# A change to a kernel

A Trainium2 kernel in Tile. Each change is traced through the code before it is run; then its result is given, and at the end why.

## The reference

~~~python
import numpy as np
def setup_inputs():
    m, k, n = 2048, 2048, 2048
    return {
        "a": np.random.randn(m, k).astype(np.float32),
        "b": np.random.randn(k, n).astype(np.float32),
        "gamma": np.random.randn(n).astype(np.float32),
        "eps": np.float32(1e-5),
    }
def reference(a: np.ndarray, b: np.ndarray, gamma: np.ndarray, eps: np.float32) -> np.ndarray:
    x = np.matmul(a, b)
    rms = np.sqrt(np.mean(x ** 2, axis=-1, keepdims=True) + eps)
    return (gamma * x / rms).astype(np.float32)
import numpy as _np_drawn
_drawn = setup_inputs
def setup_inputs():
    _np_drawn.random.seed(86419146)
    return _drawn()
~~~

## The kernel

This version passes the check below.

~~~python
from contextlib import ExitStack
import concourse.bass as bass
import concourse.tile as tile
from concourse import bass_utils, mybir
from concourse._compat import with_exitstack
from concourse.masks import make_identity
FP32 = mybir.dt.float32
BF16 = mybir.dt.bfloat16
FP16 = mybir.dt.float16
I32 = mybir.dt.int32
ACTF = mybir.ActivationFunctionType
ALU = mybir.AluOpType
@with_exitstack
def kernel_body(
    ctx: ExitStack,
    tc: tile.TileContext,
    a: bass.AP,
    b: bass.AP,
    gamma: bass.AP,
    eps: float,
    out: bass.AP,
):
    nc = tc.nc
    P = 128
    M, K = a.shape
    _, N = b.shape
    KT = K // P
    KP = KT // 2
    W2 = 2 * P
    MB = M // P
    CH = 512
    NCH = N // CH
    HALF = N // 2
    HB = 4
    NG = MB // 2
    G0 = HB // 2
    PAIR = G0 - 1
    G2 = G0 + 2
    KQ = KP // 2
    ctx.enter_context(tc.manual_schedule())
    consts = ctx.enter_context(tc.tile_pool(name="consts", bufs=1))
    a_pool = ctx.enter_context(tc.tile_pool(name="a_pool", bufs=2))
    sq_pool = ctx.enter_context(tc.tile_pool(name="sq_pool", bufs=1))
    stat_pool = ctx.enter_context(tc.tile_pool(name="stat_pool", bufs=4))
    msq_pool = ctx.enter_context(tc.tile_pool(name="msq_pool", bufs=8))
    psum = ctx.enter_context(tc.tile_pool(name="psum", bufs=1, space=bass.MemoryType.PSUM))
    inv_sqrt_n = 1.0 / float(N) ** 0.5
    tbank = psum.tile([P, CH], FP32, name="tbank")
    acc = [psum.tile([P, CH], FP32, name=f"acc_{n}") for n in range(7)]
    early = consts.tile([P, 6 * 2048], BF16, name="early")
    head_at = consts.tile([P, KT, HB, P], BF16, name="head_at")
    head_flat = head_at.rearrange("p t r m -> p (t r m)")
    raw = [[consts.tile([P, 2, HALF], BF16, name=f"b_{j}_{kp}") for kp in range(KP)]
           for j in range(2)]
    t_left = consts.tile([P, 3, KP, CH], BF16, name="t_left")
    t_right = early.rearrange("p (s k n) -> p s k n", s=3, k=KP)
    sums = [t_left, t_right]
    a0f = early[:, 0:2048].bitcast(FP32).rearrange("p (r k) -> p r k", r=HB)
    NAH = 6
    ah_slot = [early[:, 6144 + s * 1024:6144 + (s + 1) * 1024].rearrange("p (r k) -> p r k", r=HB)
               for s in range(NAH)]
    at_even = consts.tile([P, 2, KT, P], FP16, name="at_even")
    at_odd = head_flat.bitcast(FP16)[:, 0:2 * K].rearrange("p (b t m) -> p b t m", b=2, t=KT)
    x_slot = [consts.tile([P, HALF], FP32, name=f"x_{n}") for n in range(8)]
    gamma_sb = consts.tile([P, N], FP32, name="gamma_sb")
    a16_first = consts.tile([P, K], FP16, name="a16_first")
    a16_slot = {HB: x_slot[2 * HB - 1].bitcast(FP16), HB + 1: a16_first}
    t_two = {2: a16_first.bitcast(BF16), 3: head_flat[:, 2 * K:3 * K], 4: head_flat[:, 3 * K:4 * K]}
    t_two = {s: t.rearrange("p (k n) -> p k n", k=KQ) for s, t in t_two.items()}
    y_two = x_slot[5].bitcast(FP16).rearrange("p (s k m) -> p s k m", s=4, k=KQ)
    a16_half = consts.tile([P, HALF], FP16, name="a16_half")
    s_sum = {s: consts.tile([P, KP, P], FP16, name=f"s_{s}") for s in (2, 3, 4)}
    def at(mb):
        return (at_even, at_odd)[(mb // 2) % 2][:, mb % 2]
    def copy_on(engine):
        return nc.scalar.copy if engine == "A" else nc.vector.tensor_copy
    def add(out, in0, in1, op=ALU.add):
        nc.vector.tensor_tensor(out=out, in0=in0, in1=in1, op=op)
    for h, queue in enumerate((nc.sync, nc.scalar)):
        queue.dma_start(out=a0f[:, 2 * h:2 * h + 2, :],
                        in_=a[2 * h * P:(2 * h + 2) * P, 0:W2].rearrange("(r p) k -> p r k", p=P))
    def ah(kp):
        return ah_slot[(kp - 1) % NAH]
    def load_b(j, kp):
        for t in range(2):
            lo = kp * W2 + t * P
            nc.gpsimd.dma_start(out=raw[j][kp][:, t, :],
                                in_=b[lo:lo + P, j * HALF:(j + 1) * HALF])
    def load_head(kp):
        nc.gpsimd.dma_start(
            out=ah(kp),
            in_=a[0:HB * P, kp * W2:(kp + 1) * W2].rearrange("(r p) k -> p r k", p=P))
        load_b(0, kp)
    a32 = {}
    def load_half(mb, h):
        if h == 0:
            a32[mb] = a_pool.tile([P, K], FP32, name="a32")
        nc.gpsimd.dma_start(out=a32[mb][:, h * HALF:(h + 1) * HALF],
                            in_=a[mb * P:(mb + 1) * P, h * HALF:(h + 1) * HALF])
    def load_block(mb):
        if mb == HB + 4:
            a32[mb] = head_flat[:, 2 * K:].bitcast(FP32)
        else:
            a32[mb] = a_pool.tile([P, K], FP32, name="a32")
        nc.gpsimd.dma_start(out=a32[mb], in_=a[mb * P:(mb + 1) * P, :])
    def load_gamma(j):
        half = slice(j * HALF, (j + 1) * HALF)
        nc.gpsimd.dma_start(out=gamma_sb[:, half], in_=gamma[half].partition_broadcast(P))
    pace = consts.tile([P, 1], FP32, name="pace")
    def wait_for(src):
        nc.gpsimd.tensor_copy(out=pace, in_=src)
    load_b(0, 0)
    identity_f = t_left[:, 2, KP - 1, 0:2 * P].bitcast(FP32)
    make_identity(nc, identity_f)
    for kp in range(1, 4):
        load_head(kp)
    warm = sq_pool.tile([P, 2 * CH], BF16, name="sq")
    nc.vector.memset(warm, 0.0)
    nc.vector.memset(pace, 1.0)
    nc.scalar.activation(out=pace, in_=pace, func=ACTF.Sqrt)
    identity = consts.tile([P, P], BF16, name="identity")
    nc.vector.tensor_copy(out=identity, in_=identity_f)
    identity_h = consts.tile([P, P], FP16, name="identity_h")
    nc.vector.tensor_copy(out=identity_h, in_=identity_f)
    def busy(times):
        for _ in range(times):
            nc.tensor.matmul(acc[0], warm[:, 0:P], warm[:, 0:CH], start=True, stop=True)
    busy(8)
    def transpose_first():
        bank = [tbank, acc[6]]
        view = [b.rearrange("p (r m) -> p r m", r=HB) for b in bank]
        for t in range(2):
            for r in range(HB):
                nc.tensor.matmul(view[t][:, r, :], a0f[:, r, t * P:(t + 1) * P], identity_f,
                                 is_transpose=True, start=(r == 0), stop=(r == HB - 1))
        for t, copy in enumerate((nc.vector.tensor_copy, nc.scalar.copy)):
            for h in range(2):
                copy(out=head_at[:, t, 2 * h:2 * h + 2, :], in_=view[t][:, 2 * h:2 * h + 2, :])
    def transpose_head(kp):
        view = tbank.bitcast(BF16).rearrange("p (t r m) -> p t r m", t=2, r=HB)
        for t in range(2):
            for r in range(HB):
                nc.tensor.matmul(
                    view[:, t, r, :], ah(kp)[:, r, t * P:(t + 1) * P], identity,
                    is_transpose=True,
                    start=(t == 0 and r == 0), stop=(t == 1 and r == HB - 1),
                )
        nc.vector.tensor_copy(out=head_at[:, 2 * kp:2 * kp + 2, :, :], in_=view)
    a16 = {}
    def transpose_half(mb, h, bank):
        view = bank.bitcast(FP16).rearrange("p (g m) -> p g m", m=P)
        for n in range(8):
            kt = h * 8 + n
            nc.tensor.matmul(
                view[:, n, :], a16[mb][:, kt * P:(kt + 1) * P], identity_h,
                is_transpose=True, start=(n == 0), stop=(n == 7),
            )
        return view
    def take_transposed(mb, h, view, copy):
        copy(out=at(mb)[:, h * 8:(h + 1) * 8, :], in_=view)
    msq = {}
    n_sq = {}
    def new_msq(mb):
        msq[mb] = msq_pool.tile([P, NCH + 1], FP32, name="msq")
        n_sq[mb] = 1
    for mb in range(HB):
        new_msq(mb)
        nc.gpsimd.memset(msq[mb][:, 0:1], float(eps))
    norm = {}
    factor = {}
    def row_norm(mb):
        n2 = stat_pool.tile([P, 2], FP32, name="n2")
        for h in range(2):
            junk = sq_pool.tile([P, 2 * CH], BF16, name="sq")
            nc.scalar.activation(out=junk, in_=a32[mb][:, h * HALF:(h + 1) * HALF],
                                 func=ACTF.Square, scale=2.0 ** -8, accum_out=n2[:, h:h + 1])
        norm[mb] = stat_pool.tile([P, 1], FP32, name="norm")
        nc.scalar.activation(out=norm[mb], in_=n2[:, 0:1], func=ACTF.Sqrt, bias=n2[:, 1:2],
                             scale=1.0)
    def row_factor(mb):
        s = stat_pool.tile([P, 1], FP32, name="s")
        nc.vector.tensor_scalar_max(out=s, in0=norm.pop(mb), scalar1=1e-18)
        nc.vector.reciprocal(out=s, in_=s)
        nc.vector.tensor_single_scalar(out=s.bitcast(I32), in_=s.bitcast(I32),
                                       scalar=0x7F800000, op=ALU.bitwise_and)
        new_msq(mb)
        nc.vector.tensor_scalar(out=msq[mb][:, 0:1], in0=s, scalar1=s, scalar2=float(eps),
                                op0=ALU.mult, op1=ALU.mult)
        factor[mb] = s
    def row_apply(mb):
        a16[mb] = a16_slot[mb]
        nc.vector.tensor_scalar_mul(out=a16[mb], in0=a32.pop(mb), scalar1=factor.pop(mb))
    def prepare(mb):
        row_factor(mb)
        src, f = a32.pop(mb), factor.pop(mb)
        for h, dst in enumerate((a16_half, src.bitcast(FP16)[:, 0:HALF])):
            nc.vector.tensor_scalar_mul(out=dst, in0=src[:, h * HALF:(h + 1) * HALF], scalar1=f)
            nc.sync.dma_start_transpose(at(mb)[:, h * KP:(h + 1) * KP, :], dst)
    x_half = {}
    slot_of = {(r, h): r + HB * h for r in range(HB) for h in range(2)}
    for n, slots in enumerate(((0, 4, 1, 5), (2, 6, 3, 7), (0, 4, 1, 6), (7, 3, 2, 4),
                               (6, 1, 0, 3), (4, 2, 7, 1))):
        for m, slot in enumerate(slots):
            slot_of[HB + 2 * n + m % 2, m // 2] = slot
    def x_tile(mb, h):
        if (mb, h) not in x_half:
            x_half[mb, h] = x_slot[slot_of[mb, h]]
        return x_half[mb, h]
    def x_chunk(mb, c):
        return x_tile(mb, c // 2)[:, (c % 2) * CH:(c % 2 + 1) * CH]
    def square_of(mb, src):
        c = n_sq[mb]
        n_sq[mb] += 1
        sq = sq_pool.tile([P, 2 * CH], BF16, name="sq")
        nc.scalar.activation(out=sq[:, 0:src.shape[-1]], in_=src, func=ACTF.Square,
                             scale=inv_sqrt_n, accum_out=msq[mb][:, c:c + 1])
    def square_half(mb, h):
        square_of(mb, x_tile(mb, h))
    pre_of = {}
    rms_of = {}
    def take_pre(mb):
        pre_of[mb] = stat_pool.tile([P, 1], FP32, name="pre")
        add(pre_of[mb], msq[mb][:, 0:1], msq[mb][:, 1:2])
    def root(last, part):
        rms = stat_pool.tile([P, 1], FP32, name="rms")
        nc.scalar.activation(out=rms, in_=last, func=ACTF.Sqrt, bias=part, scale=1.0)
        return rms
    def inverse(rms):
        r = stat_pool.tile([P, 1], FP32, name="r")
        nc.vector.reciprocal(out=r, in_=rms)
        return r
    def square_right(mb):
        square_half(mb, 1)
        rms_of[mb] = root(msq[mb][:, 2:3], pre_of.pop(mb))
    def rows(mb, lo, hi):
        return out[mb * P:(mb + 1) * P, lo:hi]
    inverse_of = {}
    def finish(mb, order=(0, 1)):
        if mb not in inverse_of:
            inverse_of[mb] = inverse(rms_of.pop(mb))
        for h in order:
            x = x_half.pop((mb, h))
            nc.vector.scalar_tensor_tensor(
                out=x, in0=x, scalar=inverse_of[mb], in1=gamma_sb[:, h * HALF:(h + 1) * HALF],
                op0=ALU.mult, op1=ALU.mult)
            nc.sync.dma_start(out=rows(mb, h * HALF, (h + 1) * HALF), in_=x)
    def quarter(g, r, c):
        if g < G0:
            return head_at[:, c::2, 2 * g + r, :]
        return at(2 * g + r)[:, c::2, :]
    def sum_of(g, s):
        if s == 1:
            return quarter(g, 1, 0)
        return s_sum[s].bitcast(BF16) if g < G0 else s_sum[s]
    def a_sums(g, which, chained=True):
        a11, a12, a21, a22 = (quarter(g, r, c) for r in range(2) for c in range(2))
        terms = {3: (a22, sum_of(g, 2), ALU.subtract) if chained else (a11, a21, ALU.subtract),
                 1: (a21, a22, ALU.add),
                 2: (sum_of(g, 1), a11, ALU.subtract), 4: (a12, sum_of(g, 2), ALU.subtract)}
        for s in which:
            x, y, op = terms[s]
            nc.vector.tensor_tensor(out=sum_of(g, s), in0=x, in1=y, op=op)
    def b_quarter(j, kp, r, c):
        return raw[j][kp][:, r, c * CH:(c + 1) * CH]
    def b_diff(j, kp):
        add(sums[j][:, 1, kp, :], b_quarter(j, kp, 1, 1), b_quarter(j, kp, 0, 1), ALU.subtract)
    def b_rest(j, kp):
        b11, t1, b21, b22 = (b_quarter(j, kp, r, c) for r in range(2) for c in range(2))
        t2, t4 = sums[j][:, 0, kp, :], sums[j][:, 2, kp, :]
        add(t1, t1, b11, ALU.subtract)
        add(t2, b22, t1, ALU.subtract)
        add(t4, b21, t2, ALU.subtract)
    def product_matmul(g, j, m, bank, kp, start):
        lhsT = {1: lambda: quarter(g, 0, 0), 2: lambda: quarter(g, 0, 1),
                3: lambda: sum_of(g, 4), 4: lambda: quarter(g, 1, 1), 5: lambda: sum_of(g, 1),
                6: lambda: sum_of(g, 2), 7: lambda: sum_of(g, 3)}[m]()
        rhs = {1: lambda: b_quarter(j, kp, 0, 0), 2: lambda: b_quarter(j, kp, 1, 0),
               3: lambda: b_quarter(j, kp, 1, 1), 4: lambda: sums[j][:, 2, kp, :],
               5: lambda: b_quarter(j, kp, 0, 1), 6: lambda: sums[j][:, 0, kp, :],
               7: lambda: sums[j][:, 1, kp, :]}[m]()
        nc.tensor.matmul(bank, lhsT[:, kp, :], rhs, start=(start and kp == 0),
                         stop=(kp == KP - 1), skip_group_check=not start)
    def product(g, j, m, bank, start=True):
        for kp in range(KP):
            product_matmul(g, j, m, bank, kp, start)
    def z_two(h, j, k):
        return b_quarter(j, h * KQ + k, 1, 0)
    def b_two(s):
        for k in range(KQ):
            z11, z12, z21, z22 = (z_two(h, j, k) for h in range(2) for j in range(2))
            out, x, y = {1: (z12, z12, z11), 2: (t_two[2][:, k, :], z22, z12),
                         3: (t_two[3][:, k, :], z22, z12),
                         4: (t_two[4][:, k, :], z21, t_two[2][:, k, :])}[s]
            add(out, x, y, ALU.subtract)
    def a_two(g, r, h):
        return at(2 * (g + r))[:, 1::2, :][:, h * KQ:(h + 1) * KQ, :]
    def a_two_sums(g):
        a11, a12, a21, a22 = (a_two(g, r, h) for r in range(2) for h in range(2))
        y1, y2, y3, y4 = (y_two[:, n] for n in range(4))
        add(y3, a11, a21, ALU.subtract)
        add(y1, a21, a22)
        add(y2, y1, a11, ALU.subtract)
        add(y4, a12, y2, ALU.subtract)
    def step(g, m, bank):
        for k in range(KQ):
            lhsT = {1: lambda: a_two(g, 0, 0), 2: lambda: a_two(g, 0, 1),
                    3: lambda: y_two[:, 3], 4: lambda: a_two(g, 1, 1), 5: lambda: y_two[:, 0],
                    6: lambda: y_two[:, 1], 7: lambda: y_two[:, 2]}[m]()
            rhs = {1: lambda: z_two(0, 0, k), 2: lambda: z_two(1, 0, k), 3: lambda: z_two(1, 1, k),
                   4: lambda: t_two[4][:, k, :], 5: lambda: z_two(0, 1, k),
                   6: lambda: t_two[2][:, k, :], 7: lambda: t_two[3][:, k, :]}[m]()
            nc.tensor.matmul(bank, lhsT[:, k, :], rhs, start=(m in (1, 7) and k == 0),
                             stop=(k == KQ - 1), skip_group_check=m not in (1, 7))
    def head_rhs(c, kt):
        return raw[c // 2][kt // 2][:, kt % 2, (c % 2) * CH:(c % 2 + 1) * CH]
    def head_matmul(bank, r, c, kt):
        nc.tensor.matmul(bank, head_at[:, kt, r, :], head_rhs(c, kt),
                         start=(kt == 0), stop=(kt == KT - 1))
    later = [("b", kp) for kp in range(KP)] + [("a", n) for n in range(4)]
    def load_later(n):
        for _ in range(min(n, len(later))):
            kind, which = later.pop(0)
            load_b(1, which) if kind == "b" else load_half(HB + which // 2, which % 2)
    groups1 = [(r, c) for r in range(HB) for c in range(2)][:-1]
    last1 = (HB - 1, 1)
    banks = dict(zip(groups1, acc))
    def stream(kp, before, when):
        order = [(g, kt) for kt in (2 * kp, 2 * kp + 1) for g in groups1]
        if kp == KP - 1:
            def place(x):
                n, t = groups1.index(x[0]), x[1] % 2
                return (0, t, n) if n < 3 else (1, n, t)
            order.sort(key=place)
        for n, (g, kt) in enumerate(order):
            if n == when:
                for work in before:
                    work()
            head_matmul(banks[g], *g, kt)
    def stream_in_parts(g, kp):
        for t in range(2):
            nc.tensor.matmul(tbank, head_at[:, 2 * kp + t, g[0], :],
                             head_rhs(g[1], 2 * kp + t), start=(t == 0), stop=(t == 1))
        x = x_chunk(*g)
        if kp == 0:
            nc.scalar.copy(out=x, in_=tbank)
        else:
            add(x, tbank, x)
    def evict(groups, engines):
        for g, engine in zip(groups, engines):
            copy_on(engine)(out=x_chunk(*g), in_=banks[g])
    transpose_first()
    busy(4)
    for kp in range(KP):
        if kp + 4 < KP:
            load_head(kp + 4)
        else:
            load_later(1)
        before = [lambda: transpose_head(kp + 1)] if kp + 1 < KP else []
        if kp == KP - 2:
            before.append(lambda: a_sums(PAIR, (3,), False))
        stream(kp, before, len(groups1) + {0: 5, 1: 3}.get(kp, 2))
        if kp == KP - 1:
            evict(groups1, "ADADADA")
        stream_in_parts(last1, kp)
        if kp > 0:
            b_diff(0, kp - 1)
        if 0 < kp < KP - 2:
            b_rest(0, kp - 1)
    load_later(2)
    plain = [(r, c) for r in range(2) for c in (2, 3)]
    banks = dict(zip(plain, acc))
    u2, u4, p7 = acc[4:7]
    def stream_right(kp):
        first, second = ([(g, 2 * kp + t) for g in plain] for t in range(2))
        if kp == 0:
            for both in zip(first, second):
                for g, kt in both:
                    head_matmul(banks[g], *g, kt)
            product_matmul(PAIR, 1, 1, u2, kp, True)
            product_matmul(PAIR, 1, 2, u4, kp, True)
            return
        product_matmul(PAIR, 1, 1, u2, kp, True)
        for g, kt in first:
            head_matmul(banks[g], *g, kt)
        if kp == KP - 1:
            product_matmul(PAIR, 1, 7, p7, kp - 1, True)
        product_matmul(PAIR, 1, 2, u4, kp, True)
        if kp < KP - 1:
            product_matmul(PAIR, 1, 7, p7, kp - 1, True)
        for g, kt in second:
            head_matmul(banks[g], *g, kt)
    for kp in range(KP):
        load_later(1)
        b_diff(1, kp)
        stream_right(kp)
        if kp % 2 == 0:
            square_half(kp // 2, 0)
        if kp > 0:
            b_rest(1, kp - 1)
        if kp == 0:
            b_diff(0, KP - 1)
            b_rest(0, KP - 3)
        if kp == 1:
            b_rest(0, KP - 2)
            b_rest(0, KP - 1)
        if kp in (2, 3, 4):
            a_sums(PAIR, ((1,), (2,), (4,))[kp - 2])
    for j in (1, 0):
        load_gamma(j)
    load_block(HB + 2)
    r2, r3 = HB - 2, HB - 1
    x11, x12, x21, x22 = (x_chunk(r, c) for r in (r2, r3) for c in (2, 3))
    copy_on("A")(out=x11, in_=u2)
    product_matmul(PAIR, 1, 7, p7, KP - 1, True)
    b_rest(1, KP - 1)
    add(x11, u4, x11)
    evict(plain[:1], "A")
    row_norm(HB)
    row_norm(HB + 1)
    product(PAIR, 1, 6, u2, start=False)
    nc.vector.tensor_copy(out=u4, in_=u2)
    row_factor(HB)
    row_apply(HB)
    evict(plain[1:2], "D")
    row_factor(HB + 1)
    row_apply(HB + 1)
    evict(plain[2:3], "A")
    product(PAIR, 1, 3, acc[0])
    product(PAIR, 1, 5, u4, start=False)
    turned = [transpose_half(HB, h, (tbank, acc[1])[h]) for h in range(2)]
    take_transposed(HB, 0, turned[0], nc.scalar.copy)
    take_transposed(HB, 1, turned[1], nc.vector.tensor_copy)
    load_block(HB + 3)
    for r in range(HB):
        take_pre(r)
    square_right(0)
    evict(plain[3:], "A")
    square_right(1)
    def turn(h):
        view = transpose_half(HB + 1, h, (tbank, acc[2])[h])
        take_transposed(HB + 1, h, view, nc.vector.tensor_copy)
    for kp in range(KP):
        if kp == 6:
            turn(0)
        product_matmul(PAIR, 1, 4, u2, kp, False)
    turn(1)
    load_block(HB + 4)
    a_sums(G0, (3, 1, 2), False)
    def pair_ends():
        nc.scalar.copy(out=x22, in_=p7)
        nc.scalar.copy(out=x12, in_=u4)
        add(x21, u2, x22)
        add(x22, x12, x22)
        add(x12, acc[0], x12)
    halves = [(g, j) for g in range(G0, NG) for j in range(2)]
    B1, B2, B3, B7 = (acc[1], acc[0]), acc[3:5], (acc[6], acc[5]), acc[2]
    def chunks(n):
        g, j = halves[n]
        return [x_chunk(2 * g + r, 2 * j + c) for r in range(2) for c in range(2)]
    def do(n, m, copies=True):
        if n >= len(halves) or n < 0:
            return
        g, j = halves[n]
        b1, b2, b3 = B1[n % 2], B2[n % 2], B3[n % 2]
        if g >= G2:
            b1 = b2
        product(g, j, m, {1: b1, 2: b1, 3: b3, 4: b2, 5: b3, 6: b2, 7: B7}[m],
                start=m in (1, 7))
        if m == 1 and g >= G2:
            nc.scalar.copy(out=chunks(n)[0], in_=b2)
        elif m == 1:
            nc.scalar.copy(out=b2, in_=b1)
        elif m == 6:
            nc.scalar.copy(out=b3, in_=b2)
        elif m == 7 and copies:
            nc.scalar.copy(out=chunks(n)[2], in_=B7)
    def take(n, what, engine="A"):
        x11, x12, x21, x22 = chunks(n)
        if what == 11:
            copy_on(engine)(out=x11, in_=B1[n % 2])
        elif what == 12:
            copy_on(engine)(out=x12, in_=B3[n % 2])
        elif what == 22:
            add(x22, B3[n % 2], x21)
        else:
            add(x21, B2[n % 2], x21)
    def load_after(src, mb):
        wait_for(src)
        load_block(mb)
    def first_segment():
        n, g, j = 0, G0, 0
        nxt = 2 * g + 2
        do(n, 1)
        do(n, 7, False)
        finish(0, (1,))
        pair_ends()
        do(n, 2)
        row_norm(nxt)
        a_sums(g, (4,))
        finish(0, (0,))
        do(n, 6)
        do(n + 1, 1)
        prepare(nxt)
        do(n, 5)
        nc.scalar.copy(out=chunks(n)[2], in_=B7)
        take(n, 22)
        row_norm(nxt + 1)
        take(n, 11)
        finish(1)
        do(n, 4)
        take(n, 21)
        prepare(nxt + 1)
        square_half(2 * g + 1, j)
    X2, W2, Y2 = tbank, B1[1], B1[0]
    def first_sums(n):
        return [chunks(m)[0] for m in (n - 2, n - 1, n, n + 1)]
    def segment(n):
        g, j = halves[n]
        ra, rb, nxt = 2 * g, 2 * g + 1, 2 * g + 2
        more = g + 1 < NG
        if g >= G2 and (g - G2) % 2 == 1 and j == 0:
            block_segment(n)
            return
        first = g >= G2 and (g - G2) % 2 == 0
        do(n, 6)
        own = nxt + (g == NG - 2)
        if j == 0:
            finish(ra - 1)
            row_norm(own)
        elif g == G0:
            square_right(r2)
        do(n - 1, 3)
        take(n - 1, 12)
        if j == 0:
            square_right(ra - 2)
            prepare(own)
            a_sums(g, (4,))
            finish(ra - 2, (0, 1) if g < NG - 2 else (0,))
        else:
            if not first:
                square_half(ra, 0)
            if g == G0:
                square_right(r3)
                finish(r2, (1, 0))
            elif g == G0 + 1:
                finish(r3, (1,))
            elif g == G2:
                b_two(4)
            elif not first and g > G2:
                finish(ra - 2)
        if g < G2:
            do(n, 2)
            take(n, 11)
        if g == G2 - 1 and j == 1:
            b_two(3)
            b_two(1)
        do(n + 1, 1)
        if j == 1 and g + 2 < NG:
            wait_for(at(nxt + 1)[:, KT - 1, 0:1])
            if G0 < g < NG - 3:
                load_block(nxt + 2)
                wait_for(a32[nxt + 2][:, 0:1])
            load_block(nxt + 3)
        if j == 1:
            if first:
                a_two_sums(g)
            a_sums(g + 1, (1, 2))
        do(n, 7)
        if j == 0 and g < NG - 2:
            row_norm(nxt + 1)
        if j == 1:
            a_sums(g + 1, (3,))
            if g == NG - 3:
                row_norm(nxt + 2)
        do(n, 5)
        take(n, 22)
        if j == 0 and g == NG - 2:
            finish(ra - 2, (1,))
        if j == 1:
            take_pre(rb)
            if not first:
                take_pre(ra)
        do(n, 4)
        take(n, 21)
        if j == 0:
            square_half(rb, 0)
            if g < NG - 2:
                prepare(nxt + 1)
            if g == G2:
                b_two(2)
        else:
            if g == NG - 3:
                prepare(nxt + 2)
            if not first:
                square_right(rb)
            if g == G0:
                finish(r3, (0,))
    def block_segment(n):
        g, j = halves[n]
        ra, rb, nxt = 2 * g, 2 * g + 1, 2 * g + 2
        x00, x01, x10, x11 = first_sums(n)
        do(n, 6)
        step(g - 1, 1, X2)
        nc.scalar.copy(out=W2, in_=X2)
        row_norm(nxt)
        do(n - 1, 3)
        step(g - 1, 2, W2)
        step(g - 1, 6, X2)
        nc.scalar.copy(out=Y2, in_=X2)
        square_right(ra - 1)
        add(x00, W2, x00)
        prepare(nxt)
        load_after(at(nxt)[:, KT - 1, 0:1], nxt + 2)
        do(n + 1, 1)
        take(n - 1, 12)
        square_half(ra - 2, 0)
        finish(ra - 1)
        step(g - 1, 5, Y2)
        step(g - 1, 7, W2)
        step(g - 1, 4, X2)
        add(x11, Y2, x11)
        row_norm(nxt + 1)
        add(x10, W2, x10)
        add(x11, W2, x11)
        take_pre(ra - 2)
        do(n, 7)
        add(x10, X2, x10)
        a_sums(g, (4,))
        prepare(nxt + 1)
        step(g - 1, 3, Y2)
        do(n, 5)
        take(n, 22)
        add(x01, Y2, x01)
        square_right(ra - 2)
        do(n, 4)
        take(n, 21)
        square_half(rb, 0)
    def last_group():
        n = len(halves) - 2
        g = NG - 1
        ra, rb = 2 * g, 2 * g + 1
        x11, x12, x21, x22 = zip(chunks(n), chunks(n + 1))
        xa, xb = x_tile(ra, 0), x_tile(rb, 0)
        gam = [gamma_sb[:, c * CH:(c + 1) * CH] for c in range(NCH)]
        gam_left = gamma_sb[:, 0:HALF]
        def scaled_gamma(x, src, r, gamma_of_x):
            nc.vector.scalar_tensor_tensor(out=x, in0=src, scalar=r, in1=gamma_of_x,
                                           op0=ALU.mult, op1=ALU.mult)
        def by_r(x, r):
            nc.scalar.activation(out=x, in_=x, func=ACTF.Copy, scale=r)
        def by_r_pool(x, r):
            nc.gpsimd.tensor_scalar(out=x, in0=x, scalar1=r, scalar2=1.0,
                                    op0=ALU.mult, op1=ALU.mult)
        b2, b3 = [B2[(n + j) % 2] for j in range(2)], [B3[(n + j) % 2] for j in range(2)]
        x00, x01 = first_sums(n)[0:2]
        do(n, 6)
        step(g - 1, 1, X2)
        nc.scalar.copy(out=W2, in_=X2)
        square_right(rb - 2)
        do(n - 1, 3)
        step(g - 1, 2, W2)
        step(g - 1, 6, X2)
        nc.scalar.copy(out=Y2, in_=X2)
        finish(rb - 2)
        take(n - 1, 12)
        add(x00, W2, x00)
        do(n + 1, 1)
        step(g - 1, 5, Y2)
        step(g - 1, 7, W2)
        step(g - 1, 4, X2)
        square_half(ra - 2, 0)
        add(x11[1], Y2, x11[1])
        a_sums(g, (4,))
        add(x11[0], W2, x11[0])
        add(x11[1], W2, x11[1])
        take_pre(ra - 2)
        square_of(ra, x11[1])
        do(n, 5)
        nc.scalar.copy(out=x22[0], in_=b3[0])
        add(x11[0], X2, x11[0])
        step(g - 1, 3, Y2)
        add(x01, Y2, x01)
        square_right(ra - 2)
        do(n + 1, 6)
        finish(ra - 2)
        do(n, 7)
        add(x22[0], x21[0], x22[0])
        add(b2[0], b2[0], x21[0])
        add(x11[1], x11[1], gam[2], ALU.mult)
        do(n + 1, 5)
        nc.scalar.copy(out=x22[1], in_=b3[1])
        square_of(rb, x22[0])
        wide = a_pool.tile([P, K], FP32, name="a32")
        chunk = [wide[:, c * CH:(c + 1) * CH] for c in range(NCH)]
        add(chunk[1], x22[0], gam[1], ALU.mult)
        pre_b = stat_pool.tile([P, 1], FP32, name="part")
        add(pre_b, msq[rb][:, 0:1], msq[rb][:, 1:2])
        do(n, 3)
        take(n, 12)
        square_half(ra, 0)
        pre_a = stat_pool.tile([P, 1], FP32, name="pre")
        nc.vector.tensor_scalar(out=pre_a, in0=msq[ra][:, 0:1], scalar1=msq[ra][:, 1:2],
                                scalar2=msq[ra][:, 2:3], op0=ALU.add, op1=ALU.add)
        add(xa, xa, gam_left, ALU.mult)
        do(n + 1, 3)
        take(n + 1, 12)
        square_of(ra, x12[1])
        rms_a = root(msq[ra][:, 3:4], pre_a)
        r_a = inverse(rms_a)
        other = X2
        product(g, 1, 7, other)
        nc.scalar.copy(out=x21[1], in_=other)
        left, mid = xa[:, 0:CH], xa[:, CH:]
        by_r(left, r_a)
        nc.sync.dma_start(out=rows(ra, 0, CH), in_=left)
        by_r_pool(mid, r_a)
        nc.sync.dma_start(out=rows(ra, CH, HALF), in_=mid)
        by_r_pool(x11[1], r_a)
        add(b2[1], b2[1], x21[1])
        add(x22[1], x21[1], x22[1])
        scaled_gamma(x12[1], x12[1], r_a, gam[3])
        nc.sync.dma_start(out=rows(ra, HALF, N), in_=x_tile(ra, 1))
        do(n, 4)
        square_of(rb, b2[0])
        square_of(rb, x22[1])
        add(xb[:, 0:CH], b2[0], gam[0], ALU.mult)
        part = stat_pool.tile([P, 1], FP32, name="part")
        nc.vector.tensor_scalar(out=part, in0=pre_b, scalar1=msq[rb][:, 2:3],
                                scalar2=msq[rb][:, 3:4], op0=ALU.add, op1=ALU.add)
        add(chunk[3], x22[1], gam[3], ALU.mult)
        do(n + 1, 4)
        last_sq = stat_pool.tile([P, 1], FP32, name="last_sq")
        sq = sq_pool.tile([P, 2 * CH], BF16, name="sq")
        nc.scalar.activation(out=sq[:, 0:CH], in_=b2[1], func=ACTF.Square, scale=inv_sqrt_n,
                             accum_out=last_sq)
        r_b = inverse(root(last_sq, part))
        nc.vector.tensor_scalar_mul(out=xb[:, 0:CH], in0=xb[:, 0:CH], scalar1=r_b)
        nc.sync.dma_start(out=rows(rb, 0, CH), in_=xb[:, 0:CH])
        by_r(wide.rearrange("p (c n) -> p c n", n=CH)[:, 1::2, :], r_b)
        scaled_gamma(chunk[2], b2[1], r_b, gam[2])
        nc.sync.dma_start(out=rows(rb, CH, N), in_=wide[:, CH:])
    first_segment()
    for n in range(1, len(halves) - 2):
        segment(n)
    last_group()
_INS = ['a', 'b', 'gamma', 'eps']
_OUTS = [((2048, 2048), 'float32')]
_NUMBERS = {'eps': 9.999999747378752e-06}
def kernel(**inputs):
    import numpy as _np
    import concourse.bacc as _bacc
    import concourse.tile as _tile
    from concourse import mybir as _mybir
    from concourse.bass_utils import run_bass_kernel_spmd as _run
    nc = _bacc.Bacc("TRN2", target_bir_lowering=False, num_devices=1)
    arrays, args = {}, []
    for name in _INS:
        if name in _NUMBERS:
            args.append(_NUMBERS[name])
            continue
        a = _np.ascontiguousarray(inputs[name])
        if a.dtype.kind in "iu":
            a = a.astype(_np.int64)
        arrays[f"in_{name}_dram"] = a
        args.append(nc.dram_tensor(f"in_{name}_dram", a.shape, _mybir.dt.from_np(a.dtype), kind="ExternalInput").ap())
    for i, (shape, dtype) in enumerate(_OUTS):
        dt = _mybir.dt.from_np(_np.dtype(dtype))
        args.append(nc.dram_tensor(f"out_{i}_dram", shape, dt, kind="ExternalOutput").ap())
    with _tile.TileContext(nc) as tc:
        kernel_body(tc, *args)
    r = _run(nc, [arrays], core_ids=[0])
    got = tuple(r.results[0][f"out_{i}_dram"] for i in range(len(_OUTS)))
    return got[0]
~~~

## The check

Each version is built for the chip and then run in the instruction-level simulator with its race detector on. The run must end, and the outputs must be finite and agree with the reference within bounds. A version can fail by a data race, a semaphore race, a deadlock, NaN or inf, wrong values, a read of memory that it has not written, or a refusal by the build. The simulator fills memory that was never written with NaN and refuses most reads of bytes that still belong to an earlier tile. Tile gives a tile its slot at its first write; tiles of one tag take their slots in the order in which the code first writes them, while other ready work may be reordered; a deadlock over slots is found when the kernel is built. The race detector takes semaphore waits and drains, with what follows from them, as order. Queue order serves between TensorE's matmuls and transposes, except in the row-tile case below; on another engine it does not order a compute instruction's write after an earlier compute instruction's read, whatever the distance. It also counts as data races, when nothing orders them, two engines on one PSUM bank and 32-partition quadrant, reads included; two matmuls from different row tiles of one tiling mode into one bank and quadrant; and two Pool instructions in which different Q7 cores both read or both write the same 16 partitions, the cores being counted from each operand's start partition. A wait on an engine's compute instruction covers its earlier compute instructions. Most reads of SBUF or PSUM bytes last written under another tensor's name are refused, padding included.

## Change 1, to the kernel above

~~~diff
--- before.py
+++ after.py
@@ -70,6 +70,7 @@
     y_two = x_slot[5].bitcast(FP16).rearrange("p (s k m) -> p s k m", s=4, k=KQ)
     a16_half = consts.tile([P, HALF], FP16, name="a16_half")
     s_sum = {s: consts.tile([P, KP, P], FP16, name=f"s_{s}") for s in (2, 3, 4)}
+    s3_last = a16_half.rearrange("p (k m) -> p k m", k=KP)
     def at(mb):
         return (at_even, at_odd)[(mb // 2) % 2][:, mb % 2]
     def copy_on(engine):
@@ -199,7 +200,7 @@
     x_half = {}
     slot_of = {(r, h): r + HB * h for r in range(HB) for h in range(2)}
     for n, slots in enumerate(((0, 4, 1, 5), (2, 6, 3, 7), (0, 4, 1, 6), (7, 3, 2, 4),
-                               (6, 1, 0, 3), (4, 2, 7, 1))):
+                               (6, 1, 0, 3), (4, 2, 7, 5))):
         for m, slot in enumerate(slots):
             slot_of[HB + 2 * n + m % 2, m // 2] = slot
     def x_tile(mb, h):
@@ -251,6 +252,8 @@
     def sum_of(g, s):
         if s == 1:
             return quarter(g, 1, 0)
+        if s == 3 and g == NG - 1:
+            return s3_last
         return s_sum[s].bitcast(BF16) if g < G0 else s_sum[s]
     def a_sums(g, which, chained=True):
         a11, a12, a21, a22 = (quarter(g, r, c) for r in range(2) for c in range(2))
@@ -310,6 +313,39 @@
                    4: lambda: t_two[4][:, k, :], 5: lambda: z_two(0, 1, k),
                    6: lambda: t_two[2][:, k, :], 7: lambda: t_two[3][:, k, :]}[m]()
             nc.tensor.matmul(bank, lhsT[:, k, :], rhs, start=(m in (1, 7) and k == 0),
+                             stop=(k == KQ - 1), skip_group_check=m not in (1, 7))
+    def z_seven(h, j):
+        return sums[j][:, 1, h * KQ:(h + 1) * KQ, :]
+    t_seven = {}
+    y_seven = []
+    def room_seven():
+        first = a_pool.tile([P, K], FP32, name="a32").bitcast(BF16)
+        last = a_pool.tile([P, K], FP32, name="a32")
+        for s, t in ((3, first[:, 0:K]), (2, first[:, K:]), (4, last.bitcast(BF16)[:, 0:K])):
+            t_seven[s] = t.rearrange("p (k n) -> p k n", k=KQ)
+        y = last.bitcast(FP16)[:, K:].rearrange("p (s k m) -> p s k m", s=4, k=KQ)
+        y_seven.extend(y[:, n] for n in range(4))
+    def b_seven(s):
+        z11, z12, z21, z22 = (z_seven(h, j) for h in range(2) for j in range(2))
+        out, x, y = {1: (z12, z12, z11), 2: (t_seven[2], z22, z12), 3: (t_seven[3], z22, z12),
+                     4: (t_seven[4], z21, t_seven[2])}[s]
+        add(out, x, y, ALU.subtract)
+    def a_seven(r, h):
+        return sum_of(NG - 2 + r, 3)[:, h * KQ:(h + 1) * KQ, :]
+    def a_seven_sums():
+        a11, a12, a21, a22 = (a_seven(r, h) for r in range(2) for h in range(2))
+        y1, y2, y3, y4 = y_seven
+        add(y1, a21, a22)
+        add(y2, y1, a11, ALU.subtract)
+        add(y3, a11, a21, ALU.subtract)
+        add(y4, a12, y2, ALU.subtract)
+    def step_seven(m, bank):
+        lhsT = {1: a_seven(0, 0), 2: a_seven(0, 1), 3: y_seven[3], 4: a_seven(1, 1),
+                5: y_seven[0], 6: y_seven[1], 7: y_seven[2]}[m]
+        rhs = {1: z_seven(0, 0), 2: z_seven(1, 0), 3: z_seven(1, 1), 4: t_seven[4],
+               5: z_seven(0, 1), 6: t_seven[2], 7: t_seven[3]}[m]
+        for k in range(KQ):
+            nc.tensor.matmul(bank, lhsT[:, k, :], rhs[:, k, :], start=(m in (1, 7) and k == 0),
                              stop=(k == KQ - 1), skip_group_check=m not in (1, 7))
     def head_rhs(c, kt):
         return raw[c // 2][kt // 2][:, kt % 2, (c % 2) * CH:(c % 2 + 1) * CH]
@@ -635,6 +671,48 @@
         do(n, 4)
         take(n, 21)
         square_half(rb, 0)
+    def put(n, what):
+        x11, x12, x21, x22 = chunks(n)
+        if what == 22:
+            nc.scalar.copy(out=x22, in_=B3[n % 2])
+        else:
+            nc.scalar.copy(out=x21, in_=B2[n % 2])
+    def group_without_seven():
+        n = len(halves) - 4
+        g = NG - 2
+        ra, rb, last = 2 * g, 2 * g + 1, 2 * g + 3
+        do(n, 6)
+        finish(ra - 1)
+        row_norm(last)
+        do(n - 1, 3)
+        take(n - 1, 12)
+        a_sums(g, (4,))
+        prepare(last)
+        do(n + 1, 1)
+        square_right(ra - 2)
+        finish(ra - 2, (1,))
+        room_seven()
+        b_seven(3)
+        b_seven(1)
+        b_seven(2)
+        do(n, 5)
+        put(n, 22)
+        do(n, 4)
+        put(n, 21)
+        do(n + 1, 6)
+        do(n, 3)
+        take(n, 12)
+        do(n + 2, 1)
+        a_sums(g + 1, (1, 2))
+        b_seven(4)
+        a_sums(g + 1, (3,))
+        a_seven_sums()
+        do(n + 1, 5)
+        put(n + 1, 22)
+        finish(ra - 2, (0,))
+        a_two_sums(g)
+        do(n + 1, 4)
+        put(n + 1, 21)
     def last_group():
         n = len(halves) - 2
         g = NG - 1
@@ -653,39 +731,59 @@
                                     op0=ALU.mult, op1=ALU.mult)
         b2, b3 = [B2[(n + j) % 2] for j in range(2)], [B3[(n + j) % 2] for j in range(2)]
         x00, x01 = first_sums(n)[0:2]
+        before = [chunks(n - 2), chunks(n - 1)]
+        step_seven(1, B7)
+        nc.scalar.copy(out=W2, in_=B7)
         do(n, 6)
+        step_seven(6, B7)
+        nc.scalar.copy(out=Y2, in_=B7)
+        step_seven(2, W2)
+        for c in (2, 3):
+            add(before[0][c], W2, before[0][c])
+        step_seven(5, Y2)
+        nc.scalar.copy(out=x21[1], in_=Y2)
+        step_seven(7, X2)
+        nc.scalar.copy(out=x21[0], in_=X2)
+        square_half(rb - 2, 0)
+        add(x21[1], X2, x21[1])
+        step_seven(3, Y2)
+        for c in (2, 3):
+            add(before[1][c], Y2, before[1][c])
+        take_pre(rb - 2)
+        square_right(rb - 2)
+        do(n - 1, 3)
+        take(n - 1, 12)
+        step_seven(4, B7)
+        add(x21[0], B7, x21[0])
+        add(b2[0], b2[0], x21[0])
+        finish(rb - 2)
         step(g - 1, 1, X2)
         nc.scalar.copy(out=W2, in_=X2)
-        square_right(rb - 2)
-        do(n - 1, 3)
-        step(g - 1, 2, W2)
+        do(n + 1, 1)
         step(g - 1, 6, X2)
         nc.scalar.copy(out=Y2, in_=X2)
-        finish(rb - 2)
-        take(n - 1, 12)
+        step(g - 1, 2, W2)
         add(x00, W2, x00)
-        do(n + 1, 1)
         step(g - 1, 5, Y2)
-        step(g - 1, 7, W2)
+        add(x11[1], Y2, x11[1])
+        square_half(ra - 2, 0)
+        step(g - 1, 7, B7)
+        add(x11[0], B7, x11[0])
+        add(x11[1], B7, x11[1])
+        step(g - 1, 3, Y2)
+        add(x01, Y2, x01)
+        take_pre(ra - 2)
+        square_right(ra - 2)
         step(g - 1, 4, X2)
-        square_half(ra - 2, 0)
-        add(x11[1], Y2, x11[1])
+        add(x11[0], X2, x11[0])
         a_sums(g, (4,))
-        add(x11[0], W2, x11[0])
-        add(x11[1], W2, x11[1])
-        take_pre(ra - 2)
-        square_of(ra, x11[1])
+        do(n + 1, 6)
+        add(b2[1], b2[1], x21[1])
+        finish(ra - 2)
         do(n, 5)
         nc.scalar.copy(out=x22[0], in_=b3[0])
-        add(x11[0], X2, x11[0])
-        step(g - 1, 3, Y2)
-        add(x01, Y2, x01)
-        square_right(ra - 2)
-        do(n + 1, 6)
-        finish(ra - 2)
-        do(n, 7)
+        square_of(ra, x11[1])
         add(x22[0], x21[0], x22[0])
-        add(b2[0], b2[0], x21[0])
         add(x11[1], x11[1], gam[2], ALU.mult)
         do(n + 1, 5)
         nc.scalar.copy(out=x22[1], in_=b3[1])
@@ -693,8 +791,7 @@
         wide = a_pool.tile([P, K], FP32, name="a32")
         chunk = [wide[:, c * CH:(c + 1) * CH] for c in range(NCH)]
         add(chunk[1], x22[0], gam[1], ALU.mult)
-        pre_b = stat_pool.tile([P, 1], FP32, name="part")
-        add(pre_b, msq[rb][:, 0:1], msq[rb][:, 1:2])
+        add(x22[1], x21[1], x22[1])
         do(n, 3)
         take(n, 12)
         square_half(ra, 0)
@@ -703,31 +800,27 @@
                                 scalar2=msq[ra][:, 2:3], op0=ALU.add, op1=ALU.add)
         add(xa, xa, gam_left, ALU.mult)
         do(n + 1, 3)
-        take(n + 1, 12)
-        square_of(ra, x12[1])
+        square_of(ra, b3[1])
         rms_a = root(msq[ra][:, 3:4], pre_a)
+        add(chunk[3], x22[1], gam[3], ALU.mult)
         r_a = inverse(rms_a)
-        other = X2
-        product(g, 1, 7, other)
-        nc.scalar.copy(out=x21[1], in_=other)
         left, mid = xa[:, 0:CH], xa[:, CH:]
         by_r(left, r_a)
         nc.sync.dma_start(out=rows(ra, 0, CH), in_=left)
         by_r_pool(mid, r_a)
         nc.sync.dma_start(out=rows(ra, CH, HALF), in_=mid)
         by_r_pool(x11[1], r_a)
-        add(b2[1], b2[1], x21[1])
-        add(x22[1], x21[1], x22[1])
-        scaled_gamma(x12[1], x12[1], r_a, gam[3])
+        scaled_gamma(x12[1], b3[1], r_a, gam[3])
         nc.sync.dma_start(out=rows(ra, HALF, N), in_=x_tile(ra, 1))
+        square_of(rb, x22[1])
+        pre_b = stat_pool.tile([P, 1], FP32, name="part")
+        nc.vector.tensor_scalar(out=pre_b, in0=msq[rb][:, 0:1], scalar1=msq[rb][:, 1:2],
+                                scalar2=msq[rb][:, 2:3], op0=ALU.add, op1=ALU.add)
         do(n, 4)
         square_of(rb, b2[0])
-        square_of(rb, x22[1])
         add(xb[:, 0:CH], b2[0], gam[0], ALU.mult)
         part = stat_pool.tile([P, 1], FP32, name="part")
-        nc.vector.tensor_scalar(out=part, in0=pre_b, scalar1=msq[rb][:, 2:3],
-                                scalar2=msq[rb][:, 3:4], op0=ALU.add, op1=ALU.add)
-        add(chunk[3], x22[1], gam[3], ALU.mult)
+        add(part, pre_b, msq[rb][:, 3:4])
         do(n + 1, 4)
         last_sq = stat_pool.tile([P, 1], FP32, name="last_sq")
         sq = sq_pool.tile([P, 2 * CH], BF16, name="sq")
@@ -740,8 +833,9 @@
         scaled_gamma(chunk[2], b2[1], r_b, gam[2])
         nc.sync.dma_start(out=rows(rb, CH, N), in_=wide[:, CH:])
     first_segment()
-    for n in range(1, len(halves) - 2):
+    for n in range(1, len(halves) - 4):
         segment(n)
+    group_without_seven()
     last_group()
 _INS = ['a', 'b', 'gamma', 'eps']
 _OUTS = [((2048, 2048), 'float32')]
~~~

### Trace

1. The diff, in order.
   - `s3_last`: an FP16 view of `a16_half`, [P,8,128].
   - `slot_of`: block pair 14/15 goes from (4,2,7,1) to (4,2,7,5), so only (15,1) moves, from `x_slot[1]` to `x_slot[5]`.
   - `sum_of`: returns `s3_last` for s=3, g=7.
   - `z_seven`, `room_seven`, `b_seven`, `a_seven_sums`, `step_seven`: a second-level scheme for product 7 of groups 6 and 7. They touch two tiles of tag `a32`, `sums[0]`, `sums[1]` and the banks they are passed.
   - `put` and `group_without_seven`: replace segments 8 and 9.
   - `last_group`: runs `step_seven` first (banks `B7`=acc[2], `W2`=acc[0], `Y2`=acc[1], `X2`=tbank), then `step(g - 1, ...)`. It drops `product(g, 1, 7, other)` and reads `b3[1]` directly.
   - The main loop stops at n=7.

2. Constants: KP=8, KQ=4, NG=8, G2=4. `halves` has 12 entries: n=8,9 is group 6 and n=10,11 is group 7. `range(1, len(halves) - 4)` gives 1..7, and `group_without_seven` starts at n=8, g=6, so no half is lost.

3. Is `a16_half` free when `a_sums(7, (3,))` writes it? Its last other user is `prepare(15)`, through `prepare(last)` with last=2*6+3. That runs earlier in `group_without_seven`, and its transposing DMA reads the buffer before `at(15)` is complete. `a_sums(g + 1, (1, 2))` reads `at(15)`, and the DMA read against the later write is a tracked dependency on the same tensor. The name is the same too. Group 6's S3 stays in `s_sum[3]`, which nothing overwrites now. Closed.

4. Do the new `a32` tiles get slots? The pool has two. Block 14 is consumed by `prepare(14)` in segment 7 and block 15 by `prepare(15)`, both before `room_seven`. `b_seven(3)` first writes `first`; `b_seven(4)` writes `last`. Each holds 8192 bytes per partition: `first` has T3 and T2 at 4 KiB each, `last` has T4 at 4 KiB and four Y of 1 KiB. The third allocation, `wide`, is first written after all `step_seven` calls, so the slot of `first` is free by then. No cycle appears.

5. Is the `b_seven` order 3, 1, 2, 4 right? T3=z22-z12 uses the old z12; then z12 becomes T1=z12-z11; T2=z22-T1; T4=z21-T2. The in-place write destroys `sums[1][:,1,0:4]`. Its last reader as a plain operand is `do(7, 7)` in segment 7, and no plain product 7 remains. Closed.

6. Do the `step_seven` sums match? Bank `B7` holds P1, which is copied to `W2`, then P6 is added, giving U=P1+P6, copied to `Y2`. `W2` plus P2 is C11, added to `before[0]`. `Y2` plus P5 is copied to `x21[1]`, and P7 from `X2` is copied to `x21[0]` and added to `x21[1]`, giving C22. `Y2` plus P3 gives C12, added to `before[1]`. `B7` plus P4, added to `x21[0]`, gives C21. Steps 2 to 6 run with start=False over banks that ScalarE copied into. The Trainium skill says such writes leave the has_written bits alone, so an accumulating matmul adds where an earlier matmul set them. All of `W2`, `Y2` and `B7` were fully covered by earlier matmuls. The arithmetic agrees.

7. The slot change next. Group 7's x tiles become (14,0)=4, (15,0)=2, (14,1)=7, (15,1)=5. Slot 4 was (11,1), ended by `finish(ra - 1)` with ra=12. Slot 2 was (10,1), ended by `finish(ra - 2, (1,))`. Slot 7 was (10,0), ended by `finish(ra - 2, (0,))`. Slot 1 still holds (13,0) until `finish(rb - 2)` in `last_group`, which explains moving (15,1) off it.

8. Who else owns slot 5? `y_two = x_slot[5].bitcast(FP16).rearrange("p (s k m) -> p s k m", s=4, k=KQ)`, an unchanged line. It covers all 4096 bytes per partition: y1 in 0..1023, y2 in 1024..2047, y3 in 2048..3071, y4 in 3072..4095. `a_two_sums(g)` with g=6 fills them near the end of `group_without_seven`. Readers are `step(6, m, ...)` for m=3,5,6,7, all in `last_group`. Are those reads complete before (15,1) is first written?

9. Follow `last_group`. `x21[1]` is `chunks(11)[2]` = `x_chunk(15, 2)` = `x_slot[5][:, 0:512]`, bytes 0..2047, exactly y1 and y2. Early lines: `step_seven(5, Y2)`, then `nc.scalar.copy(out=x21[1], in_=Y2)`, then `add(x21[1], X2, x21[1])`. Only afterwards come `step(g - 1, 1, X2)` and `step(g - 1, 6, X2)`, whose lhsT is `y_two[:, 1]`, and `step(g - 1, 5, Y2)`, whose lhsT is `y_two[:, 0]`. No line recomputes Y between: `a_two_sums` has no call in `last_group`. The dependency tracker orders the copy after the DVE sums and the matmul after the copy; it does not restore the old values. So products 6 and 5 of `step` read the FP32 words of `x21[1]` as FP16 pairs.

10. Does a later write also reach y3 or y4? `x22[1]` (bytes 2048..4095) is first written by `nc.scalar.copy(out=x22[1], in_=b3[1])` after `do(n + 1, 5)`, which follows `step(g - 1, 3, ...)` and `step(g - 1, 7, ...)`. Those two survive.

11. Is the misread refused, or merely wrong? The bytes were written and carry one tensor name, `x_slot[5]` through views, so neither the unwritten-read nor the foreign-name refusal applies. What bit patterns arise? The content is an FP32 sum of 512-term products with A scaled to magnitude of about 4, hence hundreds in size, with a populated mantissa. The upper half-word of a value such as 0x43xxxxxx is a finite FP16. The lower half-word is mantissa bits 15..0; FP16 is NaN or inf when bits 14..10 are all ones, about 1 in 32. y2 holds 512 FP16 elements in each of 128 partitions, half of them low half-words: 32768 values, about 1000 of them NaN or inf.

12. Where do they go? `step(g - 1, 6, X2)` contracts over partitions, so each output row meets one column of Y across 128 partitions and 4 k slices, 512 values. Columns built from low half-words contain about 16 bad values each, so nearly half of `X2`'s rows become NaN. `Y2` copies it, `add(x11[1], Y2, x11[1])` and `add(x01, Y2, x01)` carry it to blocks 14 and 12, and the squares spread it along whole output rows.

13. Remaining places, briefly. `scaled_gamma(x12[1], b3[1], ...)` has one PSUM tensor input on VectorE and gamma in SBUF, which is legal. `put` uses ScalarE from PSUM to SBUF, also legal. `square_of(ra, b3[1])` reads a finished bank.

14. Weighing: the overwrite of y1 and y2 happens on every schedule, because the order comes from tracked dependencies. It is not a race and nothing refuses it. With about a thousand non-finite FP16 patterns expected in y2, the forecast is NaN in the matmuls and outputs, ahead of plain wrong values.

Verdict before the run: it produces NaN or inf (chance of passing: 3 in 100).

### Result

The version produced NaN or inf.

~~~text
NonfiniteError: the PE array's copy of I-1781's weights has 262 nan elements, 1.59912109375%
~~~

## Trying a fix

Step 9 found it: `x21[1]` overwrites `y_two[:, 1]` before `step(g - 1, 6, X2)`. The 262 NaNs of 16384 weights (1.599%) match step 11's low-half-word rate. Group 6's Y needs other storage; `at(13)`, 4096 bytes, is dead after `do(n + 1, 4)`.

~~~diff
--- before.py
+++ after.py
@@ -298,7 +298,11 @@
     def a_two(g, r, h):
         return at(2 * (g + r))[:, 1::2, :][:, h * KQ:(h + 1) * KQ, :]
+    def y_of(g):
+        if g < NG - 2:
+            return [y_two[:, n] for n in range(4)]
+        return [at(2 * g + 1)[:, n * KQ:(n + 1) * KQ, :] for n in range(4)]
     def a_two_sums(g):
         a11, a12, a21, a22 = (a_two(g, r, h) for r in range(2) for h in range(2))
-        y1, y2, y3, y4 = (y_two[:, n] for n in range(4))
+        y1, y2, y3, y4 = y_of(g)
         add(y3, a11, a21, ALU.subtract)
         add(y1, a21, a22)
@@ -308,6 +312,6 @@
         for k in range(KQ):
             lhsT = {1: lambda: a_two(g, 0, 0), 2: lambda: a_two(g, 0, 1),
-                    3: lambda: y_two[:, 3], 4: lambda: a_two(g, 1, 1), 5: lambda: y_two[:, 0],
-                    6: lambda: y_two[:, 1], 7: lambda: y_two[:, 2]}[m]()
+                    3: lambda: y_of(g)[3], 4: lambda: a_two(g, 1, 1), 5: lambda: y_of(g)[0],
+                    6: lambda: y_of(g)[1], 7: lambda: y_of(g)[2]}[m]()
             rhs = {1: lambda: z_two(0, 0, k), 2: lambda: z_two(1, 0, k), 3: lambda: z_two(1, 1, k),
                    4: lambda: t_two[4][:, k, :], 5: lambda: z_two(0, 1, k),
@@ -711,6 +715,6 @@
         put(n + 1, 22)
         finish(ra - 2, (0,))
+        do(n + 1, 4)
         a_two_sums(g)
-        do(n + 1, 4)
         put(n + 1, 21)
     def last_group():
~~~

The four Y sums fill `at(13)` exactly, under one name and dtype. Its last product is `do(n + 1, 4)`, now ahead of `a_two_sums(g)`, whose inputs are `at(12)` and `at(14)`; no later block is transposed there. Slot 5 then belongs to (15,1) alone, and no space is added. The remaining risk is a fault hidden behind the NaN, chiefly the rounding of product 7's second level; the sums and bank reuse in `last_group` recount correctly. Chance of passing: 87 in 100.

The patched version passed the check.

The pass confirms that the four Y sums of group 6 can live in `at(13)`; the patched version was not run on a chip. The patch cures the overwrite. It gives up the chance to form these sums while `do(n + 1, 4)` still reads `at(13)`. "Slot 5 then belongs to (15,1) alone" holds only for the end of the kernel: group 4's Y sums and earlier x halves still use that slot.

## Why change 1 failed

Two views may take turns on the same bytes only where each value written through one is read for the last time before the next write through the other. Dependency tracking keeps the program order of these accesses and restores no value, so when the program itself writes between a sum and its use, the sum is lost on every schedule.

The unchanged line `y_two = x_slot[5].bitcast(FP16)` gives the slot its second user. Before the change `(15, 1)` sat in slot 1, away from `y_two`. A chip would compute garbage too (not run).

The trace in hindsight. Step 9 decided it: `x21[1]` occupies "exactly y1 and y2", and its copy precedes the steps that read them. Step 11 counts for all of y2; one 128 by 128 load is a quarter of that, about 256 values. Step 6 has one false clause: of its steps 2 to 6 only 2, 3 and 5 run over banks that ScalarE copied into, `W2` and `Y2`; 4 and 6 accumulate in `B7`, which TensorE wrote and ScalarE only read, and the sums still agree. Step 1's list of what the new helpers touch leaves out `s_sum[3]` and `a16_half`, which `a_seven` reads. The result settles step 11's question whether the misread is refused or only wrong: the simulator stopped at the non-finite weights, before the spread through output rows that step 12 describes. The patched version keeps the `a32` tiles, `step_seven` sums and `s3_last` that steps 3 to 6 closed, and the slot table of step 7, so those closures agree with its run.

To carry over. When a change moves a tile to another fixed slot, list every other view of that slot, bitcast ones on unchanged lines included. Check for the bytes that they share that no write through one view falls between the write of a value through another and that value's last read. A view may be used again after the new tile's last read, if its values are formed anew.
